# A change to a kernel

A Trainium2 kernel in raw Bass for eight cores. Each change is traced through the code before it is run; then its result is given, and at the end why.

## The inputs

From the reference program:

~~~python
D_MODEL = 2048
BATCH = 8
SEQ = 2048
DEPTH = 1
MIX_WIDTH = D_MODEL
POOL_WIDTH = D_MODEL // 2
POOL_WINDOWS = (2, 4, 8, 16)
POOL_GROUP = POOL_WIDTH // len(POOL_WINDOWS)
RET_WIDTH = MIX_WIDTH - POOL_WIDTH
RET_HEADS = 4
RET_HEAD_DIM = RET_WIDTH // RET_HEADS
RET_CHUNK = 128
ROPE_BASE = 10000.0
D_FF = -(-8 * D_MODEL // (3 * 256)) * 256
IN_WIDTH = POOL_WIDTH + 4 * RET_WIDTH
N_MOD = 6
EPS = 1e-6
kernel_name = 'hybrid_pool_retention_encoder_block'
def setup_inputs(seed: int = 0) -> dict:
    key = jax.random.key(seed)
    ks = jax.random.split(key, 20)
    f32 = jnp.float32
    L = DEPTH
    def nrm(k, shape, fan_in):
        return jax.random.normal(k, shape, f32) * (fan_in ** -0.5)
    base = np.log(-np.log(1.0 - 2.0 ** (-5.0 - np.arange(RET_HEADS)))).astype(np.float32)
    return {
        'x': jax.random.normal(ks[0], (BATCH, SEQ, D_MODEL), f32),
        'c': jax.random.normal(ks[1], (BATCH, D_MODEL), f32),
        'w_ada': nrm(ks[2], (L, D_MODEL, N_MOD * D_MODEL), D_MODEL),
        'b_ada': 0.02 * jax.random.normal(ks[3], (L, N_MOD * D_MODEL), f32),
        'norm1_g': 1.0 + 0.02 * jax.random.normal(ks[4], (L, D_MODEL), f32),
        'w_in': nrm(ks[5], (L, D_MODEL, IN_WIDTH), D_MODEL),
        'pool_w': nrm(ks[6], (L, len(POOL_WINDOWS), POOL_GROUP, POOL_GROUP), POOL_GROUP),
        'pool_scale': 1.0 + 0.02 * jax.random.normal(ks[7], (L, POOL_WIDTH), f32),
        'ret_decay_fwd': jnp.asarray(base)[None, :] + 0.05 * jax.random.normal(ks[8], (L, RET_HEADS), f32),
        'ret_decay_bwd': jnp.asarray(base)[None, :] + 0.05 * jax.random.normal(ks[9], (L, RET_HEADS), f32),
        'w_out': nrm(ks[10], (L, MIX_WIDTH, D_MODEL), MIX_WIDTH),
        'norm2_g': 1.0 + 0.02 * jax.random.normal(ks[11], (L, D_MODEL), f32),
        'w_gate': nrm(ks[12], (L, D_MODEL, D_FF), D_MODEL),
        'w_up': nrm(ks[13], (L, D_MODEL, D_FF), D_MODEL),
        'w_down': nrm(ks[14], (L, D_FF, D_MODEL), D_FF),
        'final_g': 1.0 + 0.02 * jax.random.normal(ks[15], (D_MODEL,), f32),
    }
~~~

## The kernel

This version passes the check below. Parts that the changes do not touch are left out, as marked.

~~~python
import numpy as np
import concourse.bass as bass
import concourse.mybir as mybir
from concourse.bass_utils import run_bass_kernel_spmd
F32 = mybir.dt.float32
BF16 = mybir.dt.bfloat16
U8 = mybir.dt.uint8
ALU = mybir.AluOpType
AF = mybir.ActivationFunctionType
AX = mybir.AxisListType
S = 2048
D = 2048
KC = 16
DFF = 5632
NFC = 44
NCH = 16
NH = 4
# ... lines 18 to 23 left out
class Tally:
# ... lines 25 to 34 left out
    def done(self, name, *event, by=1):
        h = self.sem(name)
        self.count[name] = self.count.get(name, 0) + by
        if event:
            if self.final:
                assert self.value[event] == (name, self.count[name]), event
            else:
                assert event not in self.value, event
                self.value[event] = (name, self.count[name])
        return h, by
    def landed(self, name, *event):
        return self.done(name, *event, by=16)
    def at(self, *event):
        if not self.final:
            return None, 1
        name, v = self.value[event]
        return self.handle[name], v
# ... lines 52 to 55 left out
    def wait_ge(self, sem, v):
        if self.top.get(id(sem), 0) < v:
            self.top[id(sem)] = v
            self.e.wait_ge(sem, v)
class Count:
    def wait_ge(self, *a, **k):
        return self
    then_inc = matmul = transpose = activation = tensor_copy = tensor_tensor = tensor_scalar = wait_ge
    scalar_tensor_tensor = reciprocal = reduce_sum = memset = dma_start = wait_ge
class Arena:
# ... lines 66 to 74 left out
    def at(self, off, shape, dtype, parts=128):
        esz = 2 if dtype == BF16 else 4
        ne = int(np.prod(shape))
        assert off + ne * esz <= self.n
        ap = self.t[0:parts, off:off + ne * esz].bitcast(dtype)
        if len(shape) == 2:
            ap = ap.rearrange("p (a b) -> p a b", b=shape[1])
        elif len(shape) == 3:
            ap = ap.rearrange("p (a b c) -> p a b c", b=shape[1], c=shape[2])
        return ap
    def alloc(self, shape, dtype, parts=128):
        esz = 2 if dtype == BF16 else 4
        return self.at(self.take(int(np.prod(shape)) * esz), shape, dtype, parts)
def v256(ap):
    return ap.rearrange("p (a b) -> p a b", b=256)
def v512(ap):
    return ap.rearrange("p (a b) -> p a b", b=512)
# ... lines 92 to 100 stand in the diff
        self.steps = []
        self.freed = {b: None for b in range(8)}
        self.ngrp = 0
        self.grp_of = {}
# ... lines 105 to 108 left out
        self.slab_end = {}
        self.tile_end = {}
        self.late = []
        self.kdt_used = {}
        self.cast_of = {}
# ... lines 114 to 120 stand in the diff
        self.stat_used = {}
# ... lines 122 to 128 left out
    def add(self, *step):
        self.steps.append(step)
    def bank(self, b, *emptied_by):
        prior, self.freed[b] = self.freed[b], emptied_by
        return prior
# ... lines 134 to 138 left out
    def grp(self, key, tile):
        g = self.ngrp
        self.ngrp += 1
        self.slab_end[key] = ("grp", g)
# ... lines 143 to 171 stand in the diff
        self.add("xload", m)
    def norm(self, m):
        self.add("nrm", m, *self.stat("xn", m))
    def xtr(self, m):
        if m < NCH:
            self.add("xtr", m, self.bank(4, "hT", m, 0), self.bank(5, "hT", m, 1))
    def norm_ahead(self, m):
        if m < NCH:
            self.norm(m)
            if m + 4 < NCH:
                self.xload(m + 4)
    def prefetch(self, upto):
        while self.nwin < min(upto, len(WIN_ORDER)):
            self.add("winload", self.nwin)
            self.nwin += 1
# ... lines 187 to 194 left out
    def pool_lin(self, gi):
        for tt in range(4):
            k = self.nstg
            self.nstg += 1
            bk = [4 + (2 * (k + 1) + dc) % 4 for dc in range(2)]
# ... lines 200 to 207 left out
    def opening(self):
        self.add("init")
        for cb in range(8):
# ... lines 211 to 223 left out
        self.nmod = 0
        self.prefetch(2)
        self.add("pwload", 3)
        self.add("pwload", 2)
# ... lines 228 to 267 stand in the diff
        order = [(1, fc, tt) for fc in range(2) for tt in range(4)] + [(0, fc, tt) for tt in range(4) for fc in range(2)]
# ... lines 269 to 276 stand in the diff
                next(sa_, None)
            next(tabs, None)
            next(tabs, None)
            if i == 10:
                for _ in tabs:
                    pass
                self.cs_load()
# ... lines 284 to 299 stand in the diff
        self.ncs += 1
    def rope(self, c, h):
        for tt in range(4):
# ... lines 303 to 305 left out
            self.add("ropeA", c, h, tt, i, *self.grp((c, h), tt))
            yield
            self.add("ropeB", c, h, tt, i, *self.grp((c, h), tt))
# ... lines 309 to 317 left out
        for tt in range(4):
# ... lines 319 to 367 left out
    def alternate(self, ga, gb, lead=0, on_first=None):
        for _ in range(lead):
# ... lines 370 to 372 left out
        while live:
            for g in list(live):
                for _ in range(2):
# ... lines 376 to 382 left out
                    yield
    def produce(self, gen, cons, rate):
        acc = 0.0
        while True:
            self.flush()
            try:
                next(gen)
# ... lines 390 to 396 stand in the diff
                acc -= 1.0
                next(cons, None)
    def heads(self):
        def stream_b():
            for gi in (1, 0):
                yield from self.pool_win(gi, 0)
                yield from self.pool_win(gi, 1)
                for _ in range(2):
                    yield
# ... lines 406 to 410 left out
        self.rounds = 0
# ... lines 412 to 414 left out
        for h in range(NH):
            self.prefetch(pos + 3)
# ... lines 417 to 422 left out
            self.prefetch(pos + 5)
            self.ocons = self.outs(h)
# ... lines 425 to 431 stand in the diff
        self.live = True
        def out_round():
            if not self.live:
                return
# ... lines 436 to 442 stand in the diff
        self.add("ctload", 1)
        self.add("x1load", 1)
        self.add("bcast", 2, [(0, self.bank(0, "bc", 2, 0)), (1, self.bank(1, "bc", 2, 1)),
                              (0, self.bank(0, "bc", 2, 2)), (1, self.bank(1, "bc", 2, 3))])
        out_round()
        while self.qdone < 0:
# ... lines 449 to 492 left out
    def gateup(self):
# ... lines 494 to 496 left out
        def lanes():
# ... lines 498 to 505 left out
        for q_, (jp, tt) in enumerate(GU_SEQ):
# ... lines 507 to 518 left out
            sl = []
# ... lines 520 to 542 left out
        for tt in range(4):
# ... lines 544 to 568 left out
def build_nc():
    nc = bass.Bass("TRN2", target_bir_lowering=False)
    def din(name, shape, dt=F32):
        return nc.dram_tensor(name, shape, dt, kind="ExternalInput").ap()
    x = din("x", [S, D])
    cT = din("cT", [128, KC])
    crow = din("crow", [D])
    w_ada = din("w_ada", [48, 128, 4096])
    b_ada = din("b_ada", [128, 6 * KC])
# ... lines 578 to 593 left out
    catT = nc.dram_tensor("catT", [8, 128, KC - 2, 256], BF16).ap()
# ... lines 595 to 598 left out
    ar = Arena(nc, 207 * 1024)
    PS = [nc.alloc_psum_tensor(f"ps{i}", [128, 512], F32) for i in range(8)]
# ... lines 601 to 610 left out
    cact = ar.alloc((KC,), BF16)
    bT = ar.alloc((6, KC), F32)
    modT = ar.alloc((6, KC), F32)
# ... lines 614 to 622 left out
    o_W = [ar.take(8192) for _ in range(3)]
    o_X = ar.take(16384)
    o_hT = ar.take(65536)
    o_KV0 = ar.take(16384)
    o_CS = ar.take(8192)
# ... lines 628 to 636 left out
    LB = (L * 4 + 63) // 64 * 64
    o_up = [o_MISC + i * LB for i in range(4)]
# ... lines 639 to 642 left out
    slab_at = {"W0": o_W[0], "W1": o_W[1], "W2": o_W[2], "A0": o_X, "A1": o_X + 8192, "KVa": o_KV0, "KVb": o_KV0 + 8192}
    slab = {n_: ar.at(o_, (4096,), BF16) for n_, o_ in slab_at.items()}
    SC1 = [ar.at(o_, (4096,), BF16) for o_ in o_up + [o_sa, o_sb, o_po, o_W[2]]]
    c_bc = ar.at(o_X + 12288, (D,), BF16)
    junk = c_bc
# ... lines 648 to 660 stand in the diff
    cm = ar.at(o_CS, (514,), F32)
# ... lines 662 to 672 left out
    retn = [ar.at(o_MISC + 10752 + i * 512, (DH,), BF16) for i in range(2)]
# ... lines 674 to 680 stand in the diff
    ct = [ar.at(o_, (KC - 2, 256), BF16) for o_ in (o_KV0, o_hT + 7 * 8192)]
    tmpA = [ar.at(o_RT + i * 2048, (512,), F32) for i in range(2)]
    h2m = ar.at(o_X + 8192, (KC, 128), BF16)
    b2 = modT[:, 3, :]
# ... lines 685 to 687 left out
    h2T = [ar.at(o_, (4, KC, 128), BF16) for o_ in o_T]
    pre = [ar.at(o_KV0, (4096,), BF16), ar.at(o_x1 + 8192, (4096,), BF16)]
# ... lines 690 to 699 left out
    plan = Plan()
    T = Tally(nc)
    done, landed, at = T.done, T.landed, T.at
# ... lines 703 to 705 left out
    def nslab(jg):
# ... lines 707 to 709 left out
    def tensor(e):
        w = Waits(e)
        def group(key, g, b, fr, fc, tt):
# ... lines 713 to 715 left out
            sl = v256(slab[WIN_SLOT[WIN_ORDER.index(key)]])
# ... lines 717 to 719 left out
            ins.then_inc(*done("pe", "grp", g))
# ... lines 721 to 723 left out
        for kind, *a in plan.steps:
            if kind == "mod":
                v, cb, b, fr = a
                w.wait_ge(*at("cact1"))
# ... lines 728 to 737 stand in the diff
                m, *frs = a
                w.wait_ge(*at("ident"))
                w.wait_ge(*at("xn", m))
# ... lines 741 to 752 left out
            elif kind == "plin":
                gi, tt, k, bk, frs = a
# ... lines 755 to 771 left out
            elif kind == "vgrp":
# ... lines 773 to 777 left out
                sl = v256(slab[WIN_SLOT[WIN_ORDER.index(("v", h))]])
# ... lines 779 to 784 left out
            elif kind == "ktr":
# ... lines 786 to 789 left out
                for n in ns_:
                    for fc in range(2):
                        c0 = (n % 2) * 256 + fc * 128
                        ins = e.transpose(out=PSB[7][:, c0:c0 + 128], in_=kT[h % 2][:, fc, n * 128:(n + 1) * 128], identity=ident)
                ins.then_inc(*done("pe", "ktr", h, dirn, ns_[-1]))
            elif kind == "kdelta":
# ... lines 796 to 800 left out
                c0 = (n % 2) * 256
# ... lines 802 to 815 left out
            elif kind == "outmm":
# ... lines 817 to 831 left out
                ins.then_inc(*done("pe", "omm", h, n))
            elif kind == "outtr":
# ... lines 834 to 838 left out
                    ins = e.transpose(out=PSB[3][:, ec * 128:(ec + 1) * 128], in_=retn[n % 2][:, ec * 128:(ec + 1) * 128], identity=ident)
# ... lines 840 to 846 stand in the diff
                        kc = q_ * 4 + i
                        ins = e.matmul(PS[b][:, i * 128:(i + 1) * 128], lhsT=modT[:, v, kc:kc + 1].to_broadcast([128, 128]), rhs=tmpf[:, :],
                                       start=True, stop=True)
                    ins.then_inc(*done("pe", "bcmm", v, q_))
            elif kind == "wout":
                m, db, k, b, fr = a
                mo = (m % 2) * 128
                w.wait_ge(*at("wo", db * 2))
                w.wait_ge(*at("wo", db * 2 + 1))
                w.wait_ge(*at("ct", m // 2))
                w.wait_ge(*at("ot", NH - 1, m))
# ... lines 858 to 870 left out
            elif kind == "gu":
                q_, jp, tt, ld, sl = a
# ... lines 873 to 891 left out
            elif kind == "dn":
# ... lines 893 to 898 left out
                sl, ch = v512(wo[k % 5]), v512(chunk[tt % 2][jg])
# ... lines 900 to 904 left out
            elif kind == "dnlast":
                m, bo, fr = a
                w.wait_ge(*at(*fr))
                for jg in range(NDS):
                    w.wait_ge(*at("last", jg))
                    w.wait_ge(*at("ch", 3, jg))
                    sl, ch = v512(chunk[0][jg]), v512(chunk[1][jg])
# ... lines 912 to 915 left out
    def scalar(e):
        w = Waits(e)
        for kind, *a in plan.steps:
# ... lines 919 to 921 left out
            elif kind == "nrm":
# ... lines 923 to 929 left out
                e.activation(out=st(s_, 1), in_=st(s_, 0), func=AF.Sqrt, scale=1.0 / D, bias=epsb).then_inc(*done("act", "xsd", m))
# ... lines 931 to 936 left out
            elif kind == "pgrp":
                gi, fc, tt, g, b, _ = a
                w.wait_ge(*at("grp", g))
                if gi < 2:
                    w.wait_ge(*at("pooled", gi + 2, fc))
                u = (3 - gi) % 2 * 2 + fc
                e.activation(out=upad[u][:, 8 + tt * 512:8 + (tt + 1) * 512], in_=PS[b][:, :], func=AF.Copy).then_inc(*done("act", "ev", g))
# ... lines 944 to 955 stand in the diff
                e.activation(out=lg, in_=dec_sb, func=AF.Exp).then_inc(*done("act", "lg0"))
                w.wait_ge(*at("lg"))
                e.activation(out=cdec, in_=lg, func=AF.Exp, scale=128.0).then_inc(*done("act", "cdec"))
            elif kind == "tab":
# ... lines 960 to 965 left out
                    o, i_ = rowfb[:, h, item - 1, :], tm[:, 0:128]
# ... lines 967 to 980 stand in the diff
                h, n2, g, b, _ = a
# ... lines 982 to 989 stand in the diff
                h, tt, fc, g, b, _ = a
                w.wait_ge(*at("grp", g))
                if h == 0:
                    w.wait_ge(*at("pooled", 0, 1))
                else:
                    w.wait_ge(*at("ot", h - 1, NCH - 1))
                e.activation(out=sgT[:, fc, tt * 512:(tt + 1) * 512], in_=PS[b][:, :], func=AF.Silu).then_inc(*done("act", "ev", g))
            elif kind == "ktr":
# ... lines 998 to 1004 stand in the diff
                c0 = 256 * (ns_[0] % 2) if len(ns_) == 1 else 0
                c1 = c0 + 256 * len(ns_)
                e.activation(out=kdt2[(ns_[0] // 2) % 2][:, c0:c1], in_=PSB[7][:, c0:c1], func=AF.Copy,
                             scale=kd[:, col:col + 1]).then_inc(*done("act", "kdt", h, dirn, ns_[-1]))
            elif kind == "kcast":
                h, n, dirn, i = a
                w.wait_ge(*at("S", i))
                if dirn == "f":
                    if n >= 2:
                        w.wait_ge(*at("omm", h, n - 1))
                    elif h > 0:
                        w.wait_ge(*at("omm", h - 1, NCH - 1))
# ... lines 1017 to 1022 left out
            elif kind == "outmm":
# ... lines 1024 to 1031 left out
                e.activation(out=retn[n % 2], in_=PS[5][:, 0:256], func=AF.Square, accum_out=st(s_, 0)).then_inc(*done("act", "oss", h, n))
                w.wait_ge(*at("oss", h, n))
                e.activation(out=st(s_, 1), in_=st(s_, 0), func=AF.Sqrt, scale=1.0 / DH, bias=epsb).then_inc(*done("act", "osd", h, n))
            elif kind == "outnorm":
                h, n, s_ = a
                w.wait_ge(*at("ors", h, n))
                e.activation(out=retn[n % 2], in_=PS[5][:, 0:256], func=AF.Copy, scale=st(s_, 2)).then_inc(*done("act", "retn", h, n))
            elif kind == "bcast":
                v, banks = a
                w.wait_ge(*at(*g_last))
                for q_, (b, _) in enumerate(banks):
                    w.wait_ge(*at("bcmm", v, q_))
                    e.activation(out=g1_bc[:, q_ * 512:(q_ + 1) * 512], in_=PS[b][:, :], func=AF.Copy).then_inc(*done("act", "bc", v, q_))
            elif kind == "n2":
                m, s_, prior = a
# ... lines 1047 to 1053 stand in the diff
            elif kind == "n2tr":
# ... lines 1055 to 1060 stand in the diff
                    elif m > 0:
                        w.wait_ge(*at("h2st", m - 1))
# ... lines 1063 to 1069 left out
            elif kind == "cact4":
                w.wait_ge(*at("cin4"))
                e.activation(out=c_bc, in_=c_in4, func=AF.Silu).then_inc(*done("act", "cbc4"))
            elif kind == "gu":
                q_, jp, tt, ld, sl = a
# ... lines 1075 to 1093 left out
    def vector(e):
        w = Waits(e)
        def lane_half(fl, i, half):
            sl = slice(half * 1024, half * 1024 + 1024)
            return e.scalar_tensor_tensor(out=fl[:, sl], in0=fl[:, sl], scalar=1.0, in1=c_bc[:, sl], op0=ALU.mult, op1=ALU.mult,
                                          accum_out=macc[:, i % 2, half:half + 1])
        def lane_sum(v, col, i):
            return e.scalar_tensor_tensor(out=modT[:, v, col:col + 1], in0=macc[:, i % 2, 0:1], scalar=macc[:, i % 2, 1:2],
                                          in1=bT[:, v, col:col + 1], op0=ALU.add, op1=ALU.add)
        def pool_part(gi, fc, part):
# ... lines 1104 to 1120 left out
            if part == (0, 1, 1, 2)[gi]:
# ... lines 1122 to 1128 left out
                for sd, c0 in ((0, 8), (1, S)):
                    ev = etmp[:, sd * 8:sd * 8 + 8]
                    e.tensor_tensor(out=ev, in0=cu[:, c0:c0 + 8], in1=edge_sb[:, gi, sd, :], op=ALU.mult).then_inc(*done("dve", "edged", gi, fc, sd))
                    w.wait_ge(*at("edged", gi, fc, sd))
                    e.tensor_tensor(out=po[:, c0 - 8:c0], in0=ev, in1=up[:, c0:c0 + 8],
                                    op=ALU.subtract).then_inc(*(done("dve", "pooled", gi, fc) if sd else done("dve")))
        for kind, *a in plan.steps:
# ... lines 1136 to 1139 left out
            elif kind == "mod":
                v, cb, b, _ = a
# ... lines 1142 to 1148 stand in the diff
                e.reciprocal(out=st(s_, 2), in_=st(s_, 1)).then_inc(*done("dve", "xrs", m))
# ... lines 1150 to 1152 left out
                e.tensor_scalar(out=xh[m % 3], in0=xt[m % 4], scalar1=st(s_, 2), scalar2=None, op0=ALU.mult).then_inc(*done("dve", "xn", m))
# ... lines 1154 to 1159 left out
            elif kind == "a1":
                w.wait_ge(*at("modT", 1))
                w.wait_ge(*at("g1n"))
                e.scalar_tensor_tensor(out=a1, in0=modT[:, 1, :], scalar=1.0, in1=g1n_sb, op0=ALU.add, op1=ALU.mult).then_inc(*done("dve", "a1"))
# ... lines 1164 to 1182 left out
            elif kind == "tab":
# ... lines 1184 to 1198 left out
                else:
                    col = cm[:, 512:513] if item == 3 else cm[:, 513:514]
                    ins = e.tensor_tensor(out=tm[:, 0:1], in0=col, in1=lf if item == 3 else lb, op=ALU.mult)
                ins.then_inc(*done("dve", "tabin", h, item))
# ... lines 1203 to 1225 stand in the diff
                w.wait_ge(*at("cs", i))
                if i == 0:
                    w.wait_ge(*at("tab", NH - 1, 4))
                else:
                    w.wait_ge(*at("roped", *plan.rope_of[i - 1]))
                e.tensor_tensor(out=rt[0], in0=PS[b][:, :], in1=csb[i % 2][:, 0, :], op=ALU.mult).then_inc(*done("dve"))
                e.tensor_tensor(out=rt[1], in0=PS[b][:, :], in1=csb[i % 2][:, 1, :], op=ALU.mult).then_inc(*done("dve", "ev", g))
            elif kind == "ropeB":
                c, h, tt, i, g, b, _ = a
                sl = slice(tt * 512, (tt + 1) * 512)
                dst = kT[h % 2] if c == "k" else qT
# ... lines 1237 to 1246 stand in the diff
                w.wait_ge(*at("rope2", i))
                e.tensor_tensor(out=dst[:, 0, sl], in0=rt[0], in1=rt[2], op=ALU.subtract).then_inc(*done("dve", "rope3", i))
                w.wait_ge(*at("rope3", i))
                e.tensor_tensor(out=rt[2], in0=PS[b][:, :], in1=csb[i % 2][:, 0, :], op=ALU.mult).then_inc(*done("dve", "ev", g))
                w.wait_ge(*at("ev", g))
                e.tensor_tensor(out=dst[:, 1, sl], in0=rt[1], in1=rt[2], op=ALU.add).then_inc(*done("dve", "roped", c, h, tt))
            elif kind == "kdelta":
                h, n, dirn, first, b, i, _, _ = a
                w.wait_ge(*at("kdmm", h, dirn, n))
                if i >= 2:
                    w.wait_ge(*at("cast", *plan.s32_of[i - 2]))
                if first:
                    e.tensor_copy(out=S32[i % 2], in_=PS[b][:, :]).then_inc(*done("dve", "S", i))
                else:
                    col = h if dirn == "f" else 4 + h
# ... lines 1262 to 1280 left out
            elif kind == "outtr":
# ... lines 1282 to 1284 left out
                w.wait_ge(*at("ev", plan.g_grp[h, n // 4]))
# ... lines 1286 to 1295 left out
                    dst = rstg[r4][:, :, (n % 2) * 128:(n % 2) * 128 + 128]
# ... lines 1297 to 1303 stand in the diff
                m, db, k, b, _ = a
# ... lines 1305 to 1310 left out
                e.tensor_tensor(out=tmpA[k % 2], in0=PS[b][:, :], in1=g1_bc[:, ds_], op=ALU.mult).then_inc(*done("dve", "wo", m, db))
                w.wait_ge(*at("wo", m, db))
# ... lines 1313 to 1340 left out
            elif kind == "gu":
                q_, jp, tt, ld, sl = a
# ... lines 1343 to 1378 left out
            elif kind == "finm":
# ... lines 1380 to 1382 left out
                e.reduce_sum(out=st(s_, 0), in_=ssq[:, m * 4:m * 4 + 4], axis=AX.X).then_inc(*done("dve", "fsum", tt, m))
# ... lines 1384 to 1388 left out
    def gpsimd(e):
        w = Waits(e)
        for kind, *a in plan.steps:
            if kind == "sc1load":
                cb, = a
                e.dma_start(out=SC1[cb], in_=w_ada[8 + cb]).then_inc(*landed(f"dt{cb}" if cb < 7 else "dW2", "ada", 1, cb))
# ... lines 1395 to 1420 stand in the diff
                same = [j for j in range(i) if WIN_SLOT[j] == n_]
                if same:
                    w.wait_ge(*at(*plan.slab_end[WIN_ORDER[same[-1]]]))
                elif n_ == "A0":
                    w.wait_ge(*at("xT", NCH - 1, 1))
                c, h = WIN_ORDER[i]
                e.dma_start(out=slab[n_], in_=w_in[(WIN_BASE[c] + h * 256) // 256]).then_inc(*landed("d" + n_, "win", c, h))
            elif kind == "pwload":
                gi, = a
                if gi < 2:
                    w.wait_ge(*at("plmm", gi + 2, 3, 1))
# ... lines 1432 to 1443 stand in the diff
                    w.wait_ge(*at(*g_last))
                e.dma_start(out=wo[i], in_=w_out[i]).then_inc(*landed(f"dwo{i}", "wo", i))
            elif kind == "preload":
# ... lines 1447 to 1452 left out
                e.dma_start(out=pre[i], in_=(w_gate, w_up)[i][0]).then_inc(*landed(f"dpre{i}", "pre", i))
            elif kind == "ringload":
                k, what, key = a
                if k >= 5:
                    w.wait_ge(*at(*plan.ring_end[k - 5]))
# ... lines 1458 to 1483 left out
    def sync(e):
        w = Waits(e)
        for kind, *a in plan.steps:
# ... lines 1487 to 1492 left out
            elif kind == "xload":
                m, = a
                if m == 4:
                    w.wait_ge(*at("ada", 1, 7))
                if m >= 4:
                    w.wait_ge(*at("xn", m - 4))
                e.dma_start(out=xt[m % 4], in_=x[m * 128:(m + 1) * 128, :]).then_inc(*landed(f"dxt{m % 4}", "x", m))
            elif kind == "smallload":
                e.dma_start(out=edge_sb.rearrange("p a b c -> p (a b c)"), in_=edge).then_inc(*landed("dedge", "edge"))
                e.dma_start(out=dec_sb, in_=decay).then_inc(*landed("ddec", "dec"))
                e.dma_start(out=g2n_sb, in_=g2n).then_inc(*landed("dg2n", "g2n"))
                e.dma_start(out=psc_sb, in_=pscale).then_inc(*landed("dpsc", "psc"))
                w.wait_ge(*at("xn", 14))
                e.dma_start(out=cm, in_=cmat).then_inc(*landed("dcm", "cm"))
# ... lines 1507 to 1518 stand in the diff
                    w.wait_ge(*at("tabin", NH - 1, 4))
                else:
                    w.wait_ge(*at("roped", *plan.rope_of[i - 2]))
                e.dma_start(out=csb[i % 2].rearrange("p a b -> p (a b)"), in_=cs[i % 4]).then_inc(*landed(f"dcs{i % 2}", "cs", i))
            elif kind == "outtr":
                h, n, _ = a
                if h < NH - 1 and n % 2 == 1:
                    r4 = (n // 2) % 3
                    w.wait_ge(*at("ot", h, n))
                    e.dma_start(out=catT[n // 2][:, 8 + 2 * h:10 + 2 * h, :], in_=rstg[r4]).then_inc(*landed(f"drstg{r4}", "rst", h, n // 2))
# ... lines 1529 to 1648 left out
    for gi, w in enumerate((2, 4, 8, 16)):
# ... lines 1650 to 1654 left out
    return cs, cm, edge.reshape(128, 64), np.eye(128, dtype=np.float32)
_NC_CACHE = {}
def kernel(x, c, w_ada, b_ada, norm1_g, w_in, pool_w, pool_scale, ret_decay_fwd, ret_decay_bwd,
           w_out, norm2_g, w_gate, w_up, w_down, final_g):
    f = lambda a: np.ascontiguousarray(np.asarray(a, dtype=np.float32))
    x, c = f(x), f(c)
    cs, cm, edge, identf = _consts()
    pp = lambda v: np.ascontiguousarray(v.reshape(-1, 128).T)
    tiles = lambda w, n: np.ascontiguousarray(w.reshape(KC, 128, -1, n).transpose(2, 1, 0, 3)).reshape(-1, 128, KC * n)
# ... lines 1664 to 1672 stand in the diff
            np.concatenate([f(ret_decay_fwd)[0], f(ret_decay_bwd)[0]])[None, :], (128, 8))),
        "w_out": np.ascontiguousarray(wo).reshape(8, 128, 4096),
        "w_gate": tiles(f(w_gate)[0], 256), "w_up": tiles(f(w_up)[0], 256),
        "w_down": np.ascontiguousarray(wd).reshape(4, 128, NFC * 512),
# ... lines 1677 to 1690 left out
~~~

## The check

Each version is built for the chip and then run in the instruction-level simulator with its race detector on. The run must end, and the outputs must be finite and agree with the reference within bounds. A version can fail by a data race, a semaphore race, a deadlock, NaN or inf, wrong values, a read of memory that it has not written, or a refusal by the build. The simulator fills memory that was never written with NaN and refuses most reads of bytes that still belong to an earlier tile. The race detector takes semaphore waits and drains, with what follows from them, as order. Queue order serves between TensorE's matmuls and transposes, except in the row-tile case below; on another engine it does not order a compute instruction's write after an earlier compute instruction's read, whatever the distance. It also counts as data races, when nothing orders them, two engines on one PSUM bank and 32-partition quadrant, reads included; two matmuls from different row tiles of one tiling mode into one bank and quadrant; and two Pool instructions in which different Q7 cores both read or both write the same 16 partitions, the cores being counted from each operand's start partition. A wait on an engine's compute instruction covers its earlier compute instructions. Most reads of SBUF or PSUM bytes last written under another tensor's name are refused, padding included.

## Change 1, to the kernel above

~~~diff
--- before.py
+++ after.py
@@ -92,9 +92,9 @@
 WIN_ORDER = [("p", 3), ("p", 2), ("p", 1), ("p", 0)] + [(c, h) for h in range(NH) for c in ("k", "v", "q", "g")]
 WIN_BASE = {"p": 0, "q": 1024, "k": 2048, "v": 3072, "g": 4096}
 WIN_SLOT = ["W0", "W1", "A0", "W1", "A0", "W0", "W1", "A0", "W0", "W1", "A0", "W0", "W1", "A0", "W0", "W1", "A0", "W0", "W1", "A0"]
-SHIFT_SLOT = ["W2", "A1", "KVa", "KVb", "W2", "A1", "KVa", "W2"]
-LANES = [(v, col) for v in (3, 4, 2) for col in range(KC)]
-WO_ORDER = (0, 1, 3, 2, 4, 5, 6, 7)
+SHIFT_SLOT = ["W2", "KVa", "KVb", "A1", "W2", "KVa", "KVb", "A1"]
+MODS = [(v, cb) for v in (3, 4, 2) for cb in range(8)]
+MOD_SLOT = ["W2", "A1"]
 GU_SEQ = [(0, 0), (0, 2), (0, 3), (1, 0), (1, 2), (1, 3), (0, 1), (1, 1)] + [(jp, tt) for jp in range(2, NJP) for tt in range(4)]
 class Plan:
     def __init__(self):
@@ -114,7 +114,7 @@
         self.ns32 = 0
         self.nrope = 0
         self.ncs = 0
-        self.nlane = 0
+        self.nslab = 0
         self.nada = 0
         self.nwin = 0
         self.nstg = 0
@@ -143,29 +143,28 @@
         self.tile_end[tile] = ("grp", g)
         return g, g % 3, self.bank(g % 3, "ev", g)
     def mod_slab(self, v, cb, bank):
-        self.add("mod", v, cb, bank, self.bank(bank, "modT", v) if cb == 0 else None)
+        self.add("mod", v, cb, bank, self.freed[bank])
+        if cb == 7:
+            self.freed[bank] = ("modT", v)
     def ada_load(self):
         if self.nada < 8:
             self.add("adaload", self.nada)
             self.nada += 1
-    def lane_load(self):
-        if self.nlane < len(LANES):
-            self.add("laneload", self.nlane)
-            self.nlane += 1
+    def slab_load(self):
+        if self.nslab < len(MODS):
+            self.add("modload", self.nslab)
+            self.nslab += 1
     def mod_jobs(self):
         for cb in range(8):
             self.mod_slab(0, cb, 3)
-            if cb != 3:
-                self.ada_load()
+            self.ada_load()
             yield
-        for i in range(len(LANES)):
-            self.add("laneA", i)
-            yield
-            self.add("laneB", i)
-            self.lane_load()
+        for v, cb in MODS:
+            self.mod_slab(v, cb, 3)
+            self.slab_load()
             yield
     def mod_step(self):
-        if self.nmod < 8 + 2 * len(LANES):
+        if self.nmod < 8 + len(MODS):
             next(self.jobs)
             self.nmod += 1
     def xload(self, m):
@@ -228,40 +227,42 @@
         for m in range(4, 8):
             self.xload(m)
         groups = [(gi, fc, t) for t in range(4) for gi, fc in ((3, 0), (3, 1), (2, 0), (2, 1))]
-        after = {0: (4,), 1: (5,), 2: (6, 7)}
-        after.update({m - 5: (m,) for m in range(8, NCH)})
+        after = {1: (4,), 2: (5, 6), 3: (7,), 4: (8,), 5: (9,), 6: (10, 11), 8: (12,), 9: (13,), 10: (14, 15)}
         self.add("scale", 0)
         self.norm_ahead(4)
         for i, (gi, fc, t) in enumerate(groups):
-            if i == 10:
-                self.add("smallload")
-            if i < 3:
-                self.norm_ahead(5 + i)
             self.pool_group(gi, fc, t)
+            if i == 0:
+                self.norm_ahead(5)
             for m in after.get(i, ()):
-                if m >= 7:
-                    self.norm_ahead(m + 1)
+                if m != 6:
+                    self.norm_ahead(m + 2 if m < 6 else m + 1)
                 self.xtr(m)
                 if m % 4 == 3:
                     self.add("scale", m // 4)
+            if i == 4:
+                self.ada_load()
             if i == 10:
-                for _ in range(4):
+                self.add("smallload")
+                self.prefetch(3)
+                for _ in range(3):
                     self.ada_load()
-                self.prefetch(3)
+            if i in (11, 12, 14, 15):
+                self.mod_step()
             if i == 12:
+                self.prefetch(4)
                 for _ in self.pool_win(3, 0):
                     pass
     def pools(self):
         tabs = self.tables()
-        self.prefetch(4)
-        for _ in range(4):
-            self.mod_step()
         def stream_a():
             yield from self.pool_win(3, 1)
             yield from self.pool_lin(3)
             self.add("pwload", 1)
             yield from self.pool_win(2, 0)
             yield from self.pool_win(2, 1)
+            for _ in range(4):
+                yield
             yield from self.pool_lin(2)
             self.add("pwload", 0)
         sa_ = stream_a()
@@ -269,8 +270,6 @@
         for i, (gi, fc, tt) in enumerate(order):
             if i % 2 == 1 and self.nmod < 8:
                 self.mod_step()
-            if i == 3:
-                self.add("cload")
             self.pool_group(gi, fc, tt)
             next(sa_, None)
             if tt % 2 == 0:
@@ -284,16 +283,15 @@
                 self.cs_load()
             if i == 7:
                 self.prefetch(6)
+            if i in (11, 13, 15):
+                self.add("shift", (i - 11) // 2)
         for _ in sa_:
             pass
         while self.nmod < 8:
             self.mod_step()
-        self.pool_tile_end = dict(self.tile_end)
-        for tt in range(4):
-            self.add("shift", tt)
-        self.add("cact")
-        for _ in range(3):
-            self.lane_load()
+        self.add("shift", 3)
+        for _ in range(2):
+            self.slab_load()
     def cs_load(self):
         if self.ncs < 8 * NH:
             self.add("csload", self.ncs)
@@ -390,7 +388,7 @@
             except StopIteration:
                 return
             self.rounds += 1
-            if (self.nmod - 8) * 108 < (self.rounds - 17) * 96:
+            if (self.nmod - 8) * 88 < (self.rounds - 17) * 24:
                 self.mod_step()
             acc += rate
             while acc >= 1.0:
@@ -425,7 +423,7 @@
             self.produce(self.alternate(self.rope("q", h), self.gates(h), 4, lambda p_=pos: self.prefetch(p_ + 6)),
                          both(self.bchain(h), self.ocons), 0.8125)
             pos += 4
-        while self.nmod < 8 + 2 * len(LANES):
+        while self.nmod < 8 + len(MODS):
             self.mod_step()
         self.add("a2")
     def outproj(self):
@@ -436,7 +434,7 @@
             self.flush()
             if next(self.ocons, "end") == "end":
                 self.live = False
-        for i in WO_ORDER:
+        for i in range(8):
             self.add("woload", i)
         self.add("ctload", 0)
         self.add("x1load", 0)
@@ -648,13 +646,13 @@
     xh = [ar.at(o_X + i * 4096, (D,), BF16) for i in range(3)]
     hT = [ar.at(o_hT + t * 16384, (KC, 512), BF16) for t in range(4)]
     xt = [ar.at(o_, (D,), F32) for o_ in (o_KV0, o_KV0 + 8192, o_CS, o_RT)]
-    c_in = ar.at(o_KV0 + 8192, (D,), F32)
     upad = [ar.at(o_, (L,), F32) for o_ in o_up]
     sa, sb = ar.at(o_sa, (L,), F32), ar.at(o_sb, (L,), F32)
     pooledT = ar.at(o_po, (2, S), BF16)
     stg = [ar.at(o_stg + i * 2048, (2, 2, 256), BF16) for i in range(2)]
+    stg_up = {1: [ar.at(o_up[0] + i * 2048, (2, 2, 256), BF16) for i in range(4)],
+              0: [ar.at(o_up[2] + i * 2048, (2, 2, 256), BF16) for i in range(4)]}
     pw = [ar.at(o_pw + i * 1024, (2, 256), BF16) for i in range(2)]
-    lane = [ar.at(o_, (2048,), BF16) for o_ in (o_W[2], o_W[2] + 4096, o_X + 8192)]
     kT = [ar.at(o_, (2, S), BF16) for o_ in (o_KV0, o_KV1)]
     vtok = [ar.at(o_ + 8192, (NCH, DH), BF16) for o_ in (o_KV0, o_KV1)]
     csb = [ar.at(o_CS + i * 4096, (2, 512), F32) for i in range(2)]
@@ -674,7 +672,7 @@
     rstg = [ar.at(o_MISC + 11776 + i * 1024, (2, 256), BF16) for i in range(3)]
     assert o_MISC + 11776 + 3072 <= o_KV1
     b1 = modT[:, 0, :]
-    wo = [ar.at(o_, (4096,), BF16) for o_ in (o_W[0], o_W[2], o_W[1], o_KV0 + 8192, o_CS, o_hT, o_hT + 8192, o_hT + 16384)]
+    wo = [ar.at(o_, (4096,), BF16) for o_ in (o_KV0 + 8192, o_W[0], o_W[2], o_W[1], o_CS, o_hT, o_hT + 8192, o_hT + 16384)]
     o_x1 = o_hT + 3 * 8192
     x1 = [ar.at(o_x1 + i * 8192, (D,), F32) for i in range(3)]
     g1_bc = ar.at(o_hT + 6 * 8192, (D,), F32)
@@ -728,10 +726,11 @@
                 w.wait_ge(*at("ada", v, cb))
                 if fr:
                     w.wait_ge(*at(*fr))
-                sl = v256(SC1[cb] if v == 1 else slab[SHIFT_SLOT[cb]])
+                sl = v256(SC1[cb] if v == 1 else slab[SHIFT_SLOT[cb] if v == 0 else MOD_SLOT[cb % 2]])
                 for i in range(2):
+                    col = (256 + 16 * v if v > 1 else 0) + 2 * cb + i
                     for kc in range(KC):
-                        ins = e.matmul(PS[b][:, 2 * cb + i:2 * cb + i + 1], lhsT=sl[:, kc, i * 128:(i + 1) * 128], rhs=cact[:, kc:kc + 1],
+                        ins = e.matmul(PS[b][:, col:col + 1], lhsT=sl[:, kc, i * 128:(i + 1) * 128], rhs=cact[:, kc:kc + 1],
                                        start=(kc == 0), stop=(kc == KC - 1))
                 ins.then_inc(*done("pe", "modmm", v, cb))
             elif kind == "xtr":
@@ -840,7 +839,10 @@
                 ins.then_inc(*done("pe", "otr", h, n))
             elif kind == "bcast":
                 v, banks = a
-                w.wait_ge(*at("modT", v, KC - 1))
+                if v == 2:
+                    w.wait_ge(*at("modT", 2))
+                else:
+                    w.wait_ge(*at("modT", 5, KC - 1))
                 for q_, (b, fr) in enumerate(banks):
                     w.wait_ge(*at(*fr))
                     for i in range(4):
@@ -944,12 +946,15 @@
             elif kind == "plin":
                 gi, tt, k, bk, _ = a
                 w.wait_ge(*at("psc"))
-                if k >= 2:
+                if 2 <= k < 8:
                     w.wait_ge(*at("pst", k - 2))
+                elif k >= 8:
+                    w.wait_ge(*at("pooled", gi, 1))
+                so = stg[k % 2] if gi > 1 else stg_up[gi][tt]
                 for dc in range(2):
                     w.wait_ge(*at("plmm", gi, tt, dc))
                     col = gi * 2 + dc
-                    e.activation(out=stg[k % 2][:, :, dc, :], in_=PS[bk[dc]][:, :].rearrange("p (a b) -> p a b", b=256),
+                    e.activation(out=so[:, :, dc, :], in_=PS[bk[dc]][:, :].rearrange("p (a b) -> p a b", b=256),
                                  func=AF.Copy, scale=psc_sb[:, col:col + 1]).then_inc(*done("act", "plev", gi, tt, dc))
             elif kind == "tab0":
                 w.wait_ge(*at("dec"))
@@ -967,14 +972,10 @@
                 else:
                     o, i_ = kd[:, 4 * (item - 3) + h:4 * (item - 3) + h + 1], tm[:, 0:1]
                 e.activation(out=o, in_=i_, func=AF.Exp).then_inc(*done("act", "tab", h, item))
-            elif kind == "cact":
-                w.wait_ge(*at("cin"))
-                w.wait_ge(*at("modmm", 0, 7))
-                e.activation(out=c_bc, in_=c_in, func=AF.Silu).then_inc(*done("act", "cbc"))
             elif kind == "shift":
                 t, = a
                 w.wait_ge(*at("modT", 0))
-                w.wait_ge(*at(*plan.pool_tile_end[t]))
+                w.wait_ge(*at("grp", plan.grp_of["p", 0, 1, t]))
                 for kc in range(2, KC, 3):
                     e.activation(out=hT[t][:, kc, :], in_=hT[t][:, kc, :], func=AF.Identity, bias=b1[:, kc:kc + 1]).then_inc(*done("act", "sh", t, kc))
             elif kind == "vgrp":
@@ -982,8 +983,9 @@
                 w.wait_ge(*at("grp", g))
                 if h >= 2:
                     w.wait_ge(*at("omm", h - 2, NCH - 1))
-                elif h == 0:
-                    w.wait_ge(*at("cbc"))
+                elif h == 1:
+                    for k in range(12, 16):
+                        w.wait_ge(*at("pst", k))
                 e.activation(out=vtok[h % 2][:, n2 * 2:n2 * 2 + 2, :], in_=PS[b][:, :].rearrange("p (a b) -> p a b", b=256),
                              func=AF.Copy).then_inc(*done("act", "ev", g))
             elif kind == "ggrp":
@@ -998,7 +1000,8 @@
                 h, ns_, dirn, _, used = a
                 w.wait_ge(*at("ktr", h, dirn, ns_[-1]))
                 w.wait_ge(*at("tab", NH - 1, 4))
-                w.wait_ge(*at("pooled", 1, 1))
+                for k in range(8, 12):
+                    w.wait_ge(*at("pst", k))
                 if used:
                     w.wait_ge(*at(*used))
                 col = h if dirn == "f" else 4 + h
@@ -1047,7 +1050,7 @@
                 w.wait_ge(*at("x1f", m, 3))
                 if prior:
                     w.wait_ge(*at(*prior))
-                w.wait_ge(*at("modT", *LANES[-1]))
+                w.wait_ge(*at("modmm", *MODS[-1]))
                 e.activation(out=junk, in_=x1[m % 3], func=AF.Square, accum_out=st(s_, 0)).then_inc(*done("act", "n2ss", m))
                 w.wait_ge(*at("n2ss", m))
                 e.activation(out=st(s_, 1), in_=st(s_, 0), func=AF.Sqrt, scale=1.0 / D, bias=epsb).then_inc(*done("act", "n2sd", m))
@@ -1055,6 +1058,7 @@
                 m, half, b, direct, _ = a
                 if half == 0:
                     w.wait_ge(*at("a2"))
+                    w.wait_ge(*at("modmm", *MODS[-1]))
                     w.wait_ge(*at("n2tr", m, 0))
                     if direct:
                         w.wait_ge(*at("ot", NH - 1, NCH - 1))
@@ -1142,7 +1146,8 @@
                 if cb == 7:
                     w.wait_ge(*at("modmm", v, 7))
                     w.wait_ge(*at("bias"))
-                    e.tensor_tensor(out=modT[:, v, :], in0=PS[b][:, 0:KC], in1=bT[:, v, :], op=ALU.add).then_inc(*done("dve", "modT", v))
+                    c0 = 256 + 16 * v if v > 1 else 0
+                    e.tensor_tensor(out=modT[:, v, :], in0=PS[b][:, c0:c0 + KC], in1=bT[:, v, :], op=ALU.add).then_inc(*done("dve", "modT", v))
             elif kind == "nrm":
                 m, s_, _ = a
                 w.wait_ge(*at("xsd", m))
@@ -1203,23 +1208,11 @@
             elif kind == "shift":
                 t, = a
                 w.wait_ge(*at("modT", 0))
-                w.wait_ge(*at(*plan.pool_tile_end[t]))
+                w.wait_ge(*at("grp", plan.grp_of["p", 0, 1, t]))
                 for kc in range(KC):
                     if kc % 3 != 2:
                         e.tensor_scalar(out=hT[t][:, kc, :], in0=hT[t][:, kc, :], scalar1=b1[:, kc:kc + 1], scalar2=None,
                                         op0=ALU.add).then_inc(*done("dve", "sh", t, kc))
-            elif kind == "laneA":
-                i, = a
-                w.wait_ge(*at("cbc"))
-                w.wait_ge(*at("lane", i))
-                if i >= 2:
-                    w.wait_ge(*at("modT", *LANES[i - 2]))
-                lane_half(lane[i % 3], i, 0).then_inc(*done("dve", "lane0", i))
-            elif kind == "laneB":
-                i, = a
-                lane_half(lane[i % 3], i, 1).then_inc(*done("dve", "lane1", i))
-                w.wait_ge(*at("lane1", i))
-                lane_sum(*LANES[i], i).then_inc(*done("dve", "modT", *LANES[i]))
             elif kind == "ropeA":
                 c, h, tt, i, g, b, _ = a
                 w.wait_ge(*at("grp", g))
@@ -1237,10 +1230,13 @@
                 w.wait_ge(*at("grp", g))
                 if c == "k" and h >= 2:
                     w.wait_ge(*at("smm", h - 2, NCH - 1))
+                elif c == "k" and h == 1:
+                    for k in range(12, 16):
+                        w.wait_ge(*at("pst", k))
                 elif c == "q" and h == 0:
                     w.wait_ge(*at("plmm", 0, 3, 1))
-                    w.wait_ge(*at("pst", 15))
-                    w.wait_ge(*at("pst", 14))
+                    w.wait_ge(*at("pst", 7))
+                    w.wait_ge(*at("pst", 6))
                 elif c == "q":
                     w.wait_ge(*at("smm", h - 1, NCH - 1))
                 e.tensor_tensor(out=rt[2], in0=PS[b][:, :], in1=csb[i % 2][:, 1, :], op=ALU.mult).then_inc(*done("dve", "rope2", i))
@@ -1297,7 +1293,7 @@
                 e.tensor_tensor(out=dst, in0=PSB[3][:, 0:256].rearrange("p (a b) -> p a b", b=128), in1=sgT[:, :, ns],
                                 op=ALU.mult).then_inc(*done("dve", "ot", h, n))
             elif kind == "a2":
-                w.wait_ge(*at("modT", 4, KC - 1))
+                w.wait_ge(*at("modT", 4))
                 w.wait_ge(*at("g2n"))
                 e.scalar_tensor_tensor(out=a2, in0=modT[:, 4, :], scalar=1.0, in1=g2n_sb, op0=ALU.add, op1=ALU.mult).then_inc(*done("dve", "a2"))
             elif kind == "wout":
@@ -1395,26 +1391,24 @@
             elif kind == "adaload":
                 cb, = a
                 n_ = SHIFT_SLOT[cb]
-                if cb in (0, 4, 7):
-                    w.wait_ge(*at("modmm", 1, 7) if cb == 0 else at("modmm", 0, 0 if cb == 4 else 4))
-                elif cb == 1:
+                if cb >= 4:
+                    w.wait_ge(*at("modmm", 0, cb - 4))
+                elif n_ == "W2":
+                    w.wait_ge(*at("modmm", 1, 7))
+                elif n_ == "A1":
                     w.wait_ge(*at("xT", 14, 1))
                     w.wait_ge(*at("xsd", 15))
-                elif cb == 5:
-                    w.wait_ge(*at("modmm", 0, 1))
-                elif cb == 6:
-                    w.wait_ge(*at("modmm", 0, 2))
-                else:
-                    w.wait_ge(*at("xn", 12 if cb == 2 else 13))
+                else:
+                    w.wait_ge(*at("xn", 12 if n_ == "KVa" else 13))
                 e.dma_start(out=slab[n_], in_=w_ada[cb]).then_inc(*landed("d" + n_, "ada", 0, cb))
-            elif kind == "laneload":
+            elif kind == "modload":
                 i, = a
-                v, col = LANES[i]
-                if i >= 3:
-                    w.wait_ge(*at("lane1", i - 3))
+                v, cb = MODS[i]
+                if i >= 2:
+                    w.wait_ge(*at("modmm", *MODS[i - 2]))
                 else:
                     w.wait_ge(*at("modmm", 0, 7))
-                e.dma_start(out=lane[i % 3], in_=w_ada[v * 8 + col // 2][:, (col % 2) * 2048:(col % 2) * 2048 + 2048]).then_inc(*landed(f"dln{i % 3}", "lane", i))
+                e.dma_start(out=slab[MOD_SLOT[i % 2]], in_=w_ada[v * 8 + cb]).then_inc(*landed("d" + MOD_SLOT[i % 2], "ada", v, cb))
             elif kind == "winload":
                 i, = a
                 n_ = WIN_SLOT[i]
@@ -1432,12 +1426,14 @@
                 e.dma_start(out=pw[gi % 2], in_=pool_w[gi].rearrange("(cc p) d -> p cc d", p=128)).then_inc(*landed(f"dpw{gi % 2}", "pw", gi))
             elif kind == "woload":
                 i, = a
-                if i in (0, 2):
-                    w.wait_ge(*at(*plan.slab_end["v" if i == 0 else "q", NH - 1]))
+                if i == 0:
+                    w.wait_ge(*at("omm", 2, NCH - 1))
                 elif i == 1:
-                    w.wait_ge(*at("modT", *LANES[-1]))
+                    w.wait_ge(*at(*plan.slab_end["v", NH - 1]))
+                elif i == 2:
+                    w.wait_ge(*at("modmm", *MODS[-2]))
                 elif i == 3:
-                    w.wait_ge(*at("omm", 2, NCH - 1))
+                    w.wait_ge(*at(*plan.slab_end["q", NH - 1]))
                 elif i == 4:
                     w.wait_ge(*at("roped", "q", NH - 1, 3))
                 else:
@@ -1507,12 +1503,11 @@
             elif kind == "plin":
                 gi, tt, k, _, _ = a
                 w.wait_ge(*at("plev", gi, tt, 1))
+                so = stg[k % 2] if gi > 1 else stg_up[gi][tt]
+                ss = k % 2 if gi > 1 else 2 + k - 8
                 for th in range(2):
-                    ins = e.dma_start(out=catT[2 * tt + th][:, gi * 2:gi * 2 + 2, :], in_=stg[k % 2][:, th])
-                    ins.then_inc(*(landed(f"dstg{k % 2}", "pst", k) if th else landed(f"dstg{k % 2}")))
-            elif kind == "cload":
-                w.wait_ge(*at("modmm", 0, 3))
-                e.dma_start(out=c_in, in_=crow.partition_broadcast(128)).then_inc(*landed("dcin", "cin"))
+                    ins = e.dma_start(out=catT[2 * tt + th][:, gi * 2:gi * 2 + 2, :], in_=so[:, th])
+                    ins.then_inc(*(landed(f"dstg{ss}", "pst", k) if th else landed(f"dstg{ss}")))
             elif kind == "csload":
                 i, = a
                 if i < 2:
@@ -1664,9 +1659,9 @@
     wo = f(w_out)[0].reshape(2, 8, 128, 4, 512).transpose(3, 0, 2, 1, 4)
     wd = f(w_down)[0].reshape(NFC, 128, 4, 512).transpose(2, 1, 0, 3)
     wa = f(w_ada)[0]
-    lanes = wa[:, 4096:].reshape(D, 32, 2, 128).transpose(1, 3, 2, 0).reshape(32, 128, 4096)
+    lanes = wa[:, 10240:].reshape(D, 8, 2, 128).transpose(1, 3, 2, 0).reshape(8, 128, 4096)
     shared = {
-        "w_ada": np.concatenate([tiles(np.ascontiguousarray(wa[:, :4096]), 256), lanes], axis=0), "b_ada": pp(f(b_ada)[0]),
+        "w_ada": np.concatenate([tiles(np.ascontiguousarray(wa[:, :10240]), 256), lanes], axis=0), "b_ada": pp(f(b_ada)[0]),
         "g1n": pp(f(norm1_g)[0]), "g2n": pp(f(norm2_g)[0]), "fg": f(final_g),
         "w_in": tiles(f(w_in)[0], 256), "pool_w": f(pool_w)[0], "pscale": pp(f(pool_scale)[0]),
         "decay": np.ascontiguousarray(np.broadcast_to(
~~~

### Trace

1. Hunks in order.
 - Constants: `SHIFT_SLOT` is permuted; `LANES` becomes `MODS` (24 pairs), with slots W2 and A1.
 - `Plan`: `mod_slab` now takes `self.freed[bank]` on every cb and sets `("modT", v)` at cb 7; `slab_load` replaces `lane_load`.
 - Opening and pools: norm, xtr, adaload and mod steps are rescheduled; shifts start at i=11; four yields are added in `stream_a`.
 - Buffers: `c_in` and `lane` go; `stg_up` is added over upad 0 and 2; `wo` is reordered.
 - PE: mod columns are `256 + 16*v` for v>1; `bcast` waits change.
 - ACT: plin staging, shift, vgrp, ktr, n2 and n2tr waits. DVE: the mod read, shift, removed lanes, ropeB waits, a2.
 - Pool queue: adaload, modload, woload. Sync: plin semaphores dstg2 to dstg9, cload removed. Host: `w_ada` layout.

2. Host layout. `wa[:, :10240]` in 256-column tiles gives 40 tiles, so index v*8+cb covers v=0..4. The lanes part gives 8 more, indices 40 to 47, which is v=5. The total stays 48. `w_ada[v * 8 + cb]` for v=2,3,4 reads 16..39, matching `v256(slab)`'s [kc, 256] form. Closed.

3. Opening order. `after` gives m=4 at i=1; 5,6 at i=2; 7 at i=3 with scale 1; tile 1 groups start at i=4. m=8,9,10,11 end at i=6 with scale 2, before i=8. m=12..15 end at i=10 with scale 3, before i=12. Norms: 4 up front, 5 at i=0, 6 with m=4, 7 with m=5, none with m=6, 8 with m=7, then m+1 up to 15. Each is issued once. Could norm m need a transpose that is planned later? xh[m%3] needs m-3 consumed: norm 6 needs m=3 (earlier), norm 7 needs m=4 (i=1), norm 8 needs m=5 (i=2). Closed.

4. adaload. cb 0 (W2) waits `modmm 1,7`, since SC1[7] is W2. cb 1 (KVa = xt[0]) waits xn 12; cb 2 (KVb = xt[1]) waits xn 13; cb 3 (A1) waits `xT 14` and `xsd 15`, covering xh[2] and junk. cb 4..7 reuse the same four slots and wait `modmm 0, cb-4`. The mod steps at i=11,12,14,15 are cb 0..3 and load 4..7; cb 4..7 run at pools i=1,3,5,7. The winload at i=12 makes the Pool queue wait for the last p2 group (i=15). PE needs by then only ada 0..3, issued at i=4 and i=10, so no cycle forms.

5. Shift. `order[9]` is (0,1,0), and [11], [13], [15] are fc 1 of tiles 1..3. Shift t=0 at i=11 waits `modT 0` (mods finished at i=7) and `grp (0,1,0)` (i=9). Earlier p groups of the tile precede it on PE, and matmuls complete in program order per the Trainium skill's TensorE page. The line that fills `grp_of` is left out.

6. Modulation in bank 3. Columns: v=2 288..303, v=3 304..319, v=4 320..335. The head stage writes `PSB[3][:, ec * 128:...]`, 256 bf16 elements, which is fp32 columns 0..127. Data is disjoint. Does `start=True` of one column spoil another? The Trainium skill's PSUM page says it clears bits for the whole bank and no data; each column's 16 kc matmuls are consecutive on PE and no group stays open across a step, so no partial sum is lost.

7. Bank conflict. Does a mod matmul meet the DVE read of the transposed output? Every cb now carries `self.freed[bank]`, so a mod after outtr n waits `ot h,n`, if outtr registers bank 3 that way (that line is left out). After cb 7, `self.freed[bank] = ("modT", v)` makes the next bank-3 user wait for the DVE add. With cb 0..6 no engine reads bank 3 for the mod, so a following transpose needs only PE order. Could a mod wait on an outtr whose `outnorm` is deferred in `late` behind it? `produce` calls `self.flush()` before `next(gen)` and before `mod_step`, and consumers run after; the final loop follows a `produce` that ended just after a flush. No deadlock on the printed lines; the flush body is left out.

8. Slab ring. Two loads at the end of pools wait `modmm 0,7`; W2's last shift user is cb 4 and A1's is cb 7. Trip 2 waits `modmm 3,0`; the last, i=23 (2,7), waits `modmm 2,5`. Each PE mod waits its `ada` event, so dW2 and dA1 have one DMA in flight at a time. Load j+2 is planned after mod j, before mod j+2. Columns: DVE reads `PS[b][:, c0:c0 + KC]` at the same base, one PSUM input. Closed.

9. Removed lanes. vgrp h=0 lost `cbc`, which guarded KVb. vtok[0] is now written after `grp`, and every v=0 mod precedes that group on PE, so the KVb and KVa reads are covered; kT[0] likewise. junk and h2m lie in A1: n2 and n2tr both wait `modmm (2,7)`, A1's last reader. The a2 wait on `modT 4` follows modT 3 on DVE, so b2 is ready for n2tr. bcast waits `modT 2`.

10. stg_up. gi=1 uses upad[0] (u=0 for fc 0), 4*2048 = 8192 bytes within one `LB` buffer; gi=0 uses upad[2]. ACT waits `pooled gi,1`, after both fc readers. Each k=8..15 has its own semaphore of two DMAs, wait value 32. qT's guard moves to pst 6 and 7, the last users of stg.

11. Who overwrites stg_up? The region from o_MISC holds head scratch; the ktr evacuation waits pst 8..11, and S and its casts follow from kdt. o_KV1 is at or above o_MISC+14848, so stg_up[1] ends before it; stg_up[0] may overlap kT[1] and vtok[1], and both writers at h=1 wait pst 12..15. The q rope of h=0 already waits `plmm 0,3,1`, so the plins are planned before it. The drain of stream_b is left out, but that old wait needs the same order.

12. catT readers. Could ctload have relied on dstg being cumulative? Its lines are left out. Even then pst 6..15 are waited by ACT or DVE in heads 0 and 1, and those waits precede the `ot` behind later catT stores, so a load after a head-2 store inherits them.

13. wo order. wo[0] is KV0+8192, free after `omm 2,15`; wo[1] W0 (index 17, v3); wo[2] W2 after `modmm (2,6)`, which is MODS[-2]; wo[3] W1 (index 18, q3). All match. wo[i] still holds w_out[i], so wout indexing is unchanged.

14. Weighing. No printed line gives a fault. The riskiest new access is the mod matmul into bank 3 between head transposes, closed by `self.add("mod", v, cb, bank, self.freed[bank])`; next is stg_up under kT[1], closed by the pst 12..15 waits. What remains is left-out lines (flush, grp_of, ctload). The forecast is that the version passes.

Verdict before the run: it passes the check (chance of passing: 82 in 100).

### Result

The version passed the check. It also gave the right result on a Trainium2 chip.

## Why change 1 passed

A near version failed with a data race:

~~~text
PsumBankConflict: PSUM bank conflict (core 0): DVE READ(ps3) and the earlier PE WRITE(ps3) both use PSUM bank 3, partitions 0-31, and nothing orders them: the earlier instruction is PE instruction #2314 and engine DVE is only synchronized with PE instructions through #2275.
Prior Instruction I-2542 :  PE Matmult out=[dt.float32@ps3_set+312:[[512, 128], [1, 1]]] in=[dt.bfloat16@arena_set+614:[[105984, 128], [1, 1]], dt.bfloat16@arena_set+11232:[[105984, 128], [1, 128]]] start_tensor_calc=False stop_tensor_calc=False tile_size=(128, 128) tile_position=(0, 0) 
[cut]
~~~

From that version to this one (the hunks that bear on the fault; 5 others are left out):

~~~diff
--- before.py
+++ after.py
@@ -145,5 +144,7 @@
         return g, g % 3, self.bank(g % 3, "ev", g)
     def mod_slab(self, v, cb, bank):
-        self.add("mod", v, cb, bank, self.bank(bank, "modT", v) if cb == 0 else None)
+        self.add("mod", v, cb, bank, self.freed[bank])
+        if cb == 7:
+            self.freed[bank] = ("modT", v)
     def ada_load(self):
         if self.nada < 8:
@@ -160,5 +161,5 @@
             yield
         for v, cb in MODS:
-            self.add("mod", v, cb, 3, None)
+            self.mod_slab(v, cb, 3)
             self.slab_load()
             yield
~~~

The riskiest place is bank 3 during the heads. Modulation matmuls for v = 3, 4, 2 are issued there between the transposes of `outtr`, whose result DVE reads from the same bank. `self.add("mod", v, cb, bank, self.freed[bank])` gives every cb the bank's last release event, and PE executes it as `if fr: w.wait_ge(*at(*fr))`.

The near version queued these steps with `self.add("mod", v, cb, 3, None)`, so no wait on the bank was made. Its message names a PE write at `ps3_set+312`. Column 312 is 256 + 16·3 + 2·4, so v = 3, cb = 4, i = 0. A DVE read of ps3 was ordered only through PE #2275, while the matmul is #2314. The DVE read is likely the one in `outtr`; the message does not name its line.

The columns are disjoint from the transposes' 0 to 127, which does not help: by the Trainium skill's PSUM page and the message, two engines collide on a bank and quadrant, whatever the address. The opposite order is held by PE order and the DVE wait on the later transpose, and after cb 7 by `self.freed[bank] = ("modT", v)`.

The rate change in `produce` and the new `wo` order add no wait on bank 3.

The trace in hindsight. The forecast was right, and step 7 decided it: it named the mod matmul against the DVE read of the transposed output and the wait that now goes with every cb.

One false phrase, in step 1: "`SHIFT_SLOT` is permuted". The old list has W2 three times and KVb once; the new one has each of the four slots twice. Step 4 uses the right list, so nothing follows from the slip.

Step 7 rested on how `outtr` registers bank 3 and on the flush body, step 5 on the filling of `grp_of`, step 11 on the scratch layout and the drain of `stream_b`, step 12 on ctload's waits; all are left out. The pass settles these doubts for the checker, and the correct run shows right values on the chip.

To carry over. When matmuls move into a PSUM bank that another engine still reads between their steps, check that every such step, not just the first of its group, waits for that bank's last reader, even where the columns are disjoint.
